# Rescheduling the first half of the forgetting-attention value projection, from filler work into a block between the lead-in score slots

A Trainium2 kernel in Tile, reviewed for correctness before it was run.

## The reference

~~~python
import jax, jax.numpy as jnp
from jax import lax
import numpy as np
D_MODEL = 1024
BATCH = 1
SEQ = 1024
DEPTH = 1
N_MEM = 256
D_MIX = D_MODEL
ML_HEADS = 4
ML_DH = D_MIX // 2 // ML_HEADS
ML_W = ML_HEADS * ML_DH
ML_CHUNK = 64
CONV_W = 4
FX_HEADS = 8
FX_DH = (D_MIX - ML_W) // FX_HEADS
FX_W = FX_HEADS * FX_DH
Q_BLOCK = 128
X_HEADS = 4
X_DH = D_MODEL // X_HEADS
D_FF = 4 * D_MODEL
EPS = 1e-6
IN_SIZES = (2 * ML_W, ML_W, ML_W, ML_HEADS, ML_HEADS, FX_W, FX_W, FX_W, FX_HEADS)
IN_COLS = 4 * ML_W + 2 * ML_HEADS + 3 * FX_W + FX_HEADS
kernel_name = "hymba_mlstm_fox_hybrid"
def rmsnorm(x, g):
    xf = x.astype(jnp.float32)
    y = xf * lax.rsqrt(jnp.mean(xf * xf, axis=-1, keepdims=True) + EPS)
    return (y * g.astype(jnp.float32)).astype(x.dtype)
def causal_conv(u, w, b):
    S = u.shape[1]
    up = jnp.pad(u, ((0, 0), (CONV_W - 1, 0), (0, 0)))
    out = b
    for j in range(CONV_W):
        out = out + up[:, j:j + S] * w[j]
    return out
def mlstm_chunkwise(q, k, v, ig, lf):
    B, S, H, dh = q.shape
    nc = S // ML_CHUNK
    k = k * (dh ** -0.5)
    def to_chunks(t):
        t = t.reshape((B, nc, ML_CHUNK) + t.shape[2:])
        return jnp.moveaxis(t, (1, 3), (0, 2))
    causal = jnp.tril(jnp.ones((ML_CHUNK, ML_CHUNK), dtype=bool))
    def body(carry, xs):
        C, n, m = carry
        qc, kc, vc, ic, fc = xs
        b = jnp.cumsum(fc, axis=-1)
        g = b[..., -1]
        dmat = b[..., :, None] - b[..., None, :] + ic[..., None, :]
        dmat = jnp.where(causal, dmat, -jnp.inf)
        m_inter = b + m[..., None]
        m_t = jnp.maximum(m_inter, jnp.max(dmat, axis=-1))
        scores = jnp.einsum('bhtd,bhsd->bhts', qc, kc) * jnp.exp(dmat - m_t[..., None])
        inter = jnp.exp(m_inter - m_t)
        num = (jnp.einsum('bhts,bhsd->bhtd', scores, vc)
               + inter[..., None] * jnp.einsum('bhed,bhtd->bhte', C, qc))
        den = scores.sum(-1) + inter * jnp.einsum('bhd,bhtd->bht', n, qc)
        h = num / jnp.maximum(jnp.abs(den), jnp.exp(-m_t))[..., None]
        a = g[..., None] - b + ic
        m_new = jnp.maximum(g + m, jnp.max(a, axis=-1))
        decay = jnp.exp(g + m - m_new)
        wa = jnp.exp(a - m_new[..., None])
        C_new = decay[..., None, None] * C + jnp.einsum('bhs,bhse,bhsd->bhed', wa, vc, kc)
        n_new = decay[..., None] * n + jnp.einsum('bhs,bhsd->bhd', wa, kc)
        return (C_new, n_new, m_new), h
    init = (jnp.zeros((B, H, dh, dh), jnp.float32), jnp.zeros((B, H, dh), jnp.float32),
            jnp.zeros((B, H), jnp.float32))
    _, hs = lax.scan(body, init, (to_chunks(q), to_chunks(k), to_chunks(v), to_chunks(ig), to_chunks(lf)))
    hs = jnp.moveaxis(hs, (0, 2), (1, 3))
    return hs.reshape(B, S, H, dh)
def forgetting_attention(q, k, v, lf):
    B, S, H, dh = q.shape
    nb = S // Q_BLOCK
    cT = jnp.cumsum(lf, axis=1).transpose(0, 2, 1)
    qb = q.reshape(B, nb, Q_BLOCK, H, dh).transpose(1, 0, 2, 3, 4)
    cb = cT.reshape(B, H, nb, Q_BLOCK).transpose(2, 0, 1, 3)
    kpos = jnp.arange(S)
    scale = dh ** -0.5
    def block(args):
        qi, ci, blk = args
        qpos = blk * Q_BLOCK + jnp.arange(Q_BLOCK)
        s = jnp.einsum('bqhd,bkhd->bhqk', qi, k, preferred_element_type=jnp.float32) * scale
        s = s + (ci[..., :, None] - cT[..., None, :])
        s = jnp.where(qpos[:, None] >= kpos[None, :], s, -jnp.inf)
        p = jax.nn.softmax(s, axis=-1)
        return jnp.einsum('bhqk,bkhd->bqhd', p.astype(v.dtype), v)
    out = lax.map(block, (qb, cb, jnp.arange(nb)))
    return out.transpose(1, 0, 2, 3, 4).reshape(B, S, H, dh)
def cross_attention(h, memn, w_q, w_kv, w_o):
    B, S, D = h.shape
    M = memn.shape[1]
    q = (h @ w_q).reshape(B, S, X_HEADS, X_DH)
    k, v = jnp.split(memn @ w_kv, 2, axis=-1)
    k = k.reshape(B, M, X_HEADS, X_DH)
    v = v.reshape(B, M, X_HEADS, X_DH)
    s = jnp.einsum('bqhd,bmhd->bhqm', q, k, preferred_element_type=jnp.float32) * (X_DH ** -0.5)
    p = jax.nn.softmax(s, axis=-1)
    o = jnp.einsum('bhqm,bmhd->bqhd', p.astype(v.dtype), v).reshape(B, S, D)
    return o @ w_o
def setup_inputs(seed: int = 0) -> dict:
    key = jax.random.key(seed)
    ks = jax.random.split(key, 24)
    f32 = jnp.float32
    def w(k, shape, fan_in):
        return jax.random.normal(k, shape, f32) * (fan_in ** -0.5)
    def gain(k, shape):
        return 1.0 + 0.1 * jax.random.normal(k, shape, f32)
    def small(k, shape):
        return 0.01 * jax.random.normal(k, shape, f32)
    return {
        "x": jax.random.normal(ks[0], (BATCH, SEQ, D_MODEL), f32),
        "mem": jax.random.normal(ks[1], (BATCH, N_MEM, D_MODEL), f32),
        "ln1": gain(ks[2], (DEPTH, D_MODEL)),
        "w_in": w(ks[3], (DEPTH, D_MODEL, IN_COLS), D_MODEL),
        "ml_conv_w": w(ks[4], (DEPTH, CONV_W, 2 * ML_W), CONV_W),
        "ml_conv_b": small(ks[5], (DEPTH, 2 * ML_W)),
        "ml_b_i": small(ks[6], (DEPTH, ML_HEADS)),
        "ml_b_f": 3.0 + 0.1 * jax.random.normal(ks[7], (DEPTH, ML_HEADS), f32),
        "ml_norm": gain(ks[8], (DEPTH, ML_W)),
        "fx_b_f": 3.0 + 0.1 * jax.random.normal(ks[9], (DEPTH, FX_HEADS), f32),
        "w_out": w(ks[10], (DEPTH, D_MIX, D_MODEL), D_MIX),
        "ln_x": gain(ks[11], (DEPTH, D_MODEL)),
        "ln_mem": gain(ks[12], (DEPTH, D_MODEL)),
        "w_xq": w(ks[13], (DEPTH, D_MODEL, D_MODEL), D_MODEL),
        "w_xkv": w(ks[14], (DEPTH, D_MODEL, 2 * D_MODEL), D_MODEL),
        "w_xo": w(ks[15], (DEPTH, D_MODEL, D_MODEL), D_MODEL),
        "ln2": gain(ks[16], (DEPTH, D_MODEL)),
        "w_ff1": w(ks[17], (DEPTH, D_MODEL, D_FF), D_MODEL),
        "w_ff2": w(ks[18], (DEPTH, D_FF, D_MODEL), D_FF),
        "ln_f": gain(ks[19], (D_MODEL,)),
    }
def reference(x, mem, ln1, w_in, ml_conv_w, ml_conv_b, ml_b_i, ml_b_f, ml_norm, fx_b_f, w_out,
              ln_x, ln_mem, w_xq, w_xkv, w_xo, ln2, w_ff1, w_ff2, ln_f):
    B, S, _ = x.shape
    splits = [int(v) for v in np.cumsum(IN_SIZES)[:-1]]
    for l in range(DEPTH):
        h = rmsnorm(x, ln1[l])
        z = h @ w_in[l]
        ml_qk, ml_v, ml_o, ml_i, ml_f, fx_q, fx_k, fx_v, fx_f = jnp.split(z, splits, axis=-1)
        ml_qk = jax.nn.silu(causal_conv(ml_qk, ml_conv_w[l], ml_conv_b[l]))
        mq, mk = jnp.split(ml_qk.astype(jnp.float32), 2, axis=-1)
        mq = mq.reshape(B, S, ML_HEADS, ML_DH)
        mk = mk.reshape(B, S, ML_HEADS, ML_DH)
        mv = ml_v.astype(jnp.float32).reshape(B, S, ML_HEADS, ML_DH)
        ig = ml_i.astype(jnp.float32) + ml_b_i[l].astype(jnp.float32)
        lf = jax.nn.log_sigmoid(ml_f.astype(jnp.float32) + ml_b_f[l].astype(jnp.float32))
        mh = mlstm_chunkwise(mq, mk, mv, ig, lf)
        mh = mh * lax.rsqrt(jnp.mean(mh * mh, axis=-1, keepdims=True) + EPS)
        mh = mh * ml_norm[l].astype(jnp.float32).reshape(ML_HEADS, ML_DH)
        ml_out = (mh.reshape(B, S, ML_W) * jax.nn.sigmoid(ml_o.astype(jnp.float32))).astype(x.dtype)
        fq = fx_q.reshape(B, S, FX_HEADS, FX_DH)
        fk = fx_k.reshape(B, S, FX_HEADS, FX_DH)
        fv = fx_v.reshape(B, S, FX_HEADS, FX_DH)
        flf = jax.nn.log_sigmoid(fx_f.astype(jnp.float32) + fx_b_f[l].astype(jnp.float32))
        fx_out = forgetting_attention(fq, fk, fv, flf).reshape(B, S, FX_W)
        x = x + jnp.concatenate([ml_out, fx_out], axis=-1) @ w_out[l]
        x = x + cross_attention(rmsnorm(x, ln_x[l]), rmsnorm(mem, ln_mem[l]), w_xq[l], w_xkv[l], w_xo[l])
        u = jax.nn.relu(rmsnorm(x, ln2[l]) @ w_ff1[l])
        x = x + (u * u) @ w_ff2[l]
    return rmsnorm(x, ln_f)
_drawn_inputs = setup_inputs
def setup_inputs(seed=0):
    import zlib
    import numpy as np
    out = dict(_drawn_inputs(seed))
    spreads = {}
    factors = {'ml_conv_b': 8.0,
     'ml_b_i': 64.0,
     'ml_b_f': 30.192,
     'fx_b_f': 31.696,
     'ln_x': 5.23,
     'ln_mem': 3.704}
    for name, (base, spread) in spreads.items():
        noise = np.random.default_rng([zlib.crc32(name.encode()), seed]).standard_normal(out[name].shape)
        drawn = base * np.exp(spread * noise) if base else spread * noise
        out[name] = __import__('jax').numpy.asarray(drawn.astype(out[name].dtype))
    for name, factor in factors.items():
        out[name] = (out[name] * factor).astype(out[name].dtype)
    return out
~~~

## The kernel before

This version passed the check below.

Parts that the change does not touch are left out, as marked.

~~~python
from contextlib import ExitStack, contextmanager
import numpy as np
import concourse.bass as bass
import concourse.tile as tile
from concourse import mybir
from concourse._compat import with_exitstack
F32 = mybir.dt.float32
F32R = mybir.dt.float32r
AF = mybir.ActivationFunctionType
ALU = mybir.AluOpType
PSUM = bass.MemoryType.PSUM
DRAM = bass.MemoryType.DRAM
COMPUTE = (mybir.EngineType.PE, mybir.EngineType.Activation, mybir.EngineType.DVE, mybir.EngineType.Pool)
P = 128
T = 1024
TH = 512
D = 1024
KT = D // P
NM = 256
MLH = 4
FXH = 8
FXD = 64
XH = 4
DFF = 4096
KX = 1
CA, CB = {0: (2, 2), 1: (1, 2), 2: (1, 4)}[KX]
EPS = 1e-6
BIG = 1e30
# ... lines 29 to 35 left out
def hybrid_layer(ctx: ExitStack, tc: tile.TileContext, a: dict, out: bass.AP):
    nc = tc.nc
    v, s, g = nc.vector, nc.scalar, nc.gpsimd
    pool = ctx.enter_context(tc.tile_pool(name="sb", bufs=1))
    psum = ctx.enter_context(tc.tile_pool(name="ps", bufs=1, space=PSUM))
    dram = ctx.enter_context(tc.tile_pool(name="dr", bufs=1, space=DRAM))
# ... lines 42 to 45 left out
    def sb(tag, shape, bufs, dt=F32):
        return pool.tile(shape, dt, tag=tag, name=name(tag), bufs=bufs)
# ... lines 48 to 52 left out
    BUFS = dict(a=1, b=2, c=2, d=2, e=2, f=2, p=2, y=1)
# ... lines 54 to 62 left out
    PBUFS = dict(sc=3, mm=1, m2=1, tp=2, ov=1)
    def ps_tile(tag):
        return psum.tile([P, 512], F32, tag=tag, name=name(tag), bufs=PBUFS[tag])
# ... lines 66 to 77 left out
    def const(n, shape, dt=F32):
        return pool.tile(shape, dt, tag=n, name=n, bufs=1)
# ... lines 80 to 93 left out
    vec = const("vec", [P, a["vec"].shape[1]])
    def split(hi, lo, src, scale=None):
        if scale is None:
            s.activation(hi, src, AF.Copy)
            return v.tensor_tensor(out=lo, in0=src, in1=hi.bitcast(F32), op=ALU.subtract)
# ... lines 99 to 104 left out
    def in_order():
        traced = nc.cur_bb.bb.instructions
        last = traced[-1]
        yield
        start = next(k for k in reversed(range(len(traced))) if traced[k] is last) + 1
        for i in traced[start:]:
            if i.engine not in COMPUTE:
                continue
            if i.engine in last_of:
                tc.add_manual_dep(
# ... lines 115 to 130 left out
    def weight_parts(raw):
# ... lines 132 to 135 left out
        return hi, lo
    def mm3(ps, w, x, first, last, more=False):
        nc.tensor.matmul(ps, w[1], x[0], start=first, stop=False, skip_group_check=more)
        nc.tensor.matmul(ps, w[0], x[1], start=False, stop=False, skip_group_check=more)
        nc.tensor.matmul(ps, w[0], x[0], start=False, stop=last, skip_group_check=more)
    def both(pair, f):
        return f(pair[0]), f(pair[1])
    def rsqrt_guess(out_, sums, scale, n, over=None):
        var = col("var", n)
        if over is None:
            v.tensor_scalar(out=var, in0=sums, scalar1=scale, scalar2=EPS, op0=ALU.mult, op1=ALU.add)
        else:
# ... lines 148 to 162 left out
    def spread(ps, cols, n):
        for t in range(n):
            nc.tensor.matmul(ps[:, t * P : (t + 1) * P], cols[:, t : t + 1].broadcast_to([P, P]), ident, start=True, stop=True)
    def sum_cols(ps, src, n):
        for t in range(n):
            nc.tensor.matmul(ps[:, t : t + 1], src[:, t * P : (t + 1) * P], ones, start=True, stop=True)
    def square_sum(acc, x, first, by=s, add=v):
        sq = acc if first else w2("c")[:, : x.shape[-1]]
# ... lines 171 to 174 left out
        if not first:
            add.tensor_tensor(out=acc, in0=sq, in1=acc, op=ALU.add)
    def rsqrt_sums(acc, r, nt, parts=1, bank=None, over=None, how=rsqrt_cols):
        ps = (bank or ov_)()
        for t in range(nt):
# ... lines 180 to 183 left out
    rowd = dram.tile([4, T], F32, name="rowd")
    def to_row(dst, cols, n, at, bank=None):
        ps = (bank or ov_)()
        nc.tensor.transpose(ps[:n, :P], cols, ident)
        s.activation(dst[:n, :P], ps[:n, :P], AF.Copy)
        load(at.rearrange("o (t q) -> (o t) q", t=n), dst[:n, :P])
        w = min(dst.shape[1], n * P)
        return load(dst, at[:, :w].broadcast_to([P, w]))
    row = const("row", [P, T])
    rcol = const("rcol", [P, 8])
    def proj(w, x, tiles, kn=KT, order=None, into=None):
        wv = both(w, lambda t: t.rearrange("p (k c) -> p k c", k=kn))
        for half, n in order or [(hf, n) for n in range(tiles) for hf in range(2)]:
            ps = mm() if into is None else into
            for k in range(kn):
                mm3(ps, both(wv, lambda t: t[:, k, n * P : (n + 1) * P]), both(x[half], lambda t: t[:, k]), k == 0, k == kn - 1)
            yield n, half, ps
    VEC = {}
# ... lines 202 to 205 left out
    kxd = dram.tile([XH, P, 2, 2, NM], F32, name="kxd")
    vxd = dram.tile([XH, P, 2, 2, NM], F32, name="vxd")
    hmd = dram.tile([P, 2, KT, NM], F32, name="hmd")
# ... lines 209 to 256 left out
    GC = 16
    WV = 256 + GC
# ... lines 259 to 272 left out
    def cut_gates(i):
        w = both(ws[i], lambda z: z[:, :, 256:])
        split(*w, wg_raw[:, 3 * i : min(3 * i + 3, KT)])
    wide = [w4() for _ in range(3)]
    pairs_ = lambda hf, k: (xa, xb)[hf][:, k - 1 : k + 1].rearrange("p a b -> p (a b)")
# ... lines 278 to 282 left out
    GW = 12
    z, e, q, lf = (small[:, i:j].rearrange("p (t c) -> p t c", c=c) for i, j, c in ((0, 128, GC), (128, 224, GW), (224, 320, GW), (320, 416, GW)))
    def first_sink(hf, t):
        ps = tiles[hf][t]
        mv_sink(4 * hf + t, 0, ps[:, :256])
        v.tensor_scalar(out=z[:, 4 * hf + t], in0=ps[:, 256:], scalar1=rcol[:, 4 * hf + t : 4 * hf + t + 1], scalar2=None, op0=ALU.mult)
    with in_order():
        for k in range(KT):
# ... lines 291 to 333 left out
    for to, n_, b in ((0, 4, "b_i"), (4, GW, "b_f")):
        nc.tensor.matmul(ps[:, to : to + n_], vec[:, VEC[b] : VEC[b] + 1].broadcast_to([P, P]), ident[:, 0:n_], start=True, stop=True)
    v.tensor_tensor(out=z, in0=z, in1=ps[:, :GC].rearrange("p (o c) -> p o c", o=1).broadcast_to([P, 8, GC]), op=ALU.add)
    zf = z[:, :, 4:]
# ... lines 338 to 342 left out
    for c in poly[2:]:
        v.scalar_tensor_tensor(out=q, in0=q, scalar=c, in1=e, op0=ALU.add, op1=ALU.mult)
    v.scalar_tensor_tensor(out=lf, in0=zf, scalar=0.0, in1=q, op0=ALU.min, op1=ALU.subtract)
    steps, cum, rel, run = (t[:GW] for t in quarters())
    on = w4((GW, T))
    g.memset(on, 1.0)
    rows = dram.tile([MLH, T], F32, name="rows")
    left = dram.tile([MLH, TH], F32, name="left")
    gcol = const("gcol", [P, 8, MLH])
    emc = const("emc", [P, 8, MLH])
    decay = dram.tile([2, 2, GW, T], F32, name="decay")
    def gate_rows():
# ... lines 355 to 365 left out
        for hf in range(2):
            c = slice(hf * TH, hf * TH + TH)
            v.tensor_tensor(out=rel[0:MLH, c], in0=ips[hf][:MLH], in1=cum[0:MLH, c], op=ALU.subtract)
        v.tensor_tensor_scan(out=run[0:MLH], data0=rel[0:MLH], data1=rel[0:MLH], initial=0.0, op0=ALU.max, op1=ALU.max)
        top = steps
        v.tensor_tensor(out=top[0:MLH], in0=cum[0:MLH], in1=run[0:MLH], op=ALU.add)
        neg = on
        v.tensor_scalar(out=neg[0:MLH], in0=run[0:MLH], scalar1=-1.0, scalar2=None, op0=ALU.mult)
        load(rows, neg[0:MLH])
        w = run[0:MLH, 0:TH]
        s.activation(w, rel[0:MLH, 0:TH], AF.Exp, bias=neg[0:MLH, TH - 1 : TH])
        load(left, w)
    def gate_cols():
# ... lines 379 to 384 left out
        for sign in range(2):
            split(cut[0], cut[1], cum, 1.0 - 2.0 * sign)
            for p_ in range(2):
                load(decay[sign, p_], cut[p_].bitcast(F32))
    def token_major(w_src, sink, cs=(0, 1), between={}):
        for c in cs:
            ws = [both(weights(w_src[c, i]), lambda t: t.rearrange("p (k c) -> p k c", k=4)) for i in range(2)]
# ... lines 392 to 416 left out
    def carried(hd, y):
# ... lines 418 to 436 left out
        hi, lo = c2[:, 0:P], c2[:, P:]
        v.tensor_scalar(out=n_, in0=n_, scalar1=0.5, scalar2=None, op0=ALU.mult)
        v.tensor_scalar(out=m1, in0=m0, scalar1=-1.0, scalar2=None, op0=ALU.mult)
        split(hi, lo, c32)
        return m1, (hi, lo), n_
    def carry(hd, q, y, m1, c, n_):
# ... lines 443 to 445 left out
        ps = mm()
        mm3(ps, c, both(q, lambda t: t[:, TH:]), True, True)
        num, den = w2("f"), w2("b")
        v.tensor_tensor(out=num, in0=ps, in1=e, op=ALU.mult)
        v.scalar_tensor_tensor(out=den, in0=y[:, TH:], scalar=n_, in1=e, op0=ALU.mult, op1=ALU.mult)
        return num, den
    mix = dram.tile([2, 2, P, KT, TH], F32, name="mix")
    facd = dram.tile([MLH, T], F32, name="facd")
    def ml_head(hd, q, k, og, num1, den1):
# ... lines 455 to 458 left out
        for hf in range(2):
# ... lines 460 to 464 left out
            for j in range(4 * hf, last + 1):
                d0 = j - 4 * hf
                c0 = min(d0 * P, 256)
                sp = sc()
                ks = both(k, lambda z: z[:, j * P : (j + 1) * P])
                mm3(sp[:, c0:], ks, both(q, lambda z: z[:, hf * TH + c0 : hf * TH + TH]), True, True)
                wt = acc if j == 0 else w2("c")
                s.activation(wt[:, c0:], nmb[:, c0:], AF.Exp, bias=gcol[:, j, hd : hd + 1])
# ... lines 473 to 495 left out
            nums.append(nsb)
        v.tensor_tensor(out=dens, in0=dens, in1=emc[:, :, hd], op=ALU.max)
        rd = col("rd", 8)
        v.reciprocal(rd, dens)
# ... lines 500 to 519 left out
    fqk = dram.tile([2, 2, 4, P, T], F32, name="fqk")
# ... lines 521 to 529 left out
    fvd = dram.tile([FXH, P, 8, 2 * FXD], F32, name="fvd")
    def fv_sink(t, c, ps):
        o = rotate("b", "p", "c").bitcast(F32R).rearrange("p (h e c) -> p h e c", h=4, e=2)
        split(o[:, :, 0], o[:, :, 1], ps.rearrange("p (h c) -> p h c", h=4), rcol[:, t : t + 1])
        load(fvd[4 * c : 4 * c + 4, :, t].rearrange("h p c -> p h c"), o.bitcast(F32).rearrange("p h e c -> p h (e c)"))
    closing = iter(())
    def ml_project(hd):
        qk = quarters(F32R) if hd % 2 else [w4(dt=F32R) for _ in range(4)]
        q, k = qk[:2], qk[2:]
        yk = conv_silu(MLH + hd, *k)
        next(closing, None)
        fx_project(0, hd)
        next(closing, None)
        state = carried(hd, yk)
        next(closing, None)
        yq = conv_silu(hd, *q)
        fx_project(1, hd)
# ... lines 547 to 554 left out
    turn[0] = 0
    token_major(a["w_mv"], mv_sink, (1,), {2: row_first, 4: gate_rows})
    gate_cols()
    banks[:] = ["mm", "tp", "m2", "tp"]
    closing = mem_prepare()
    ready = ml_project(0)
    for hd in range(MLH):
        closing = ml_head(hd, *ready)
        next(closing)
        if hd < MLH - 1:
            ready = ml_project(hd + 1)
# ... lines 566 to 587 left out
    def mask():
        while masks:
            nc.tensor.matmul(masks.pop(0), identb, causal, start=False, stop=True)
    class Tile:
        def __init__(self, hd, i, pt):
            self.hd, self.i, self.pt = hd, i, pt
            self.wid = (i + 1) * P
            step = 384 if self.wid == 640 else TH
            self.parts = [(c0, min(c0 + step, self.wid)) for c0 in range(0, self.wid, step)]
            self.mxs, self.dens = col("mx", 2), col("den", 2)
            self.ps = []
        def score(self, e):
            qs, kh, qs2, kl = (stacks[self.hd % 2][:, i] for i in range(4))
            it = slice(self.i * P, self.wid)
            c0, c1 = self.parts[e]
            c2 = max(c1, c0 + 256)
            sp = sc()
            nc.tensor.matmul(sp[:, : c2 - c0], qs2[:, it], kl[:, c0:c2], start=True, stop=False)
            nc.tensor.matmul(sp[:, : c2 - c0], qs[:, it], kh[:, c0:c2], start=False, stop=c1 < self.wid)
            if c1 == self.wid:
                masks.append(sp[:, c1 - c0 - P : c1 - c0])
            self.ps.append(sp[:, : c1 - c0])
        def top(self, e):
            v.tensor_reduce(out=self.mxs[:, e : e + 1], in_=self.ps[e], axis=mybir.AxisListType.X, op=ALU.max, negate=True)
            if e:
                v.tensor_tensor(out=self.mxs[:, 1:2], in0=self.mxs[:, 0:1], in1=self.mxs[:, 1:2], op=ALU.min)
        def exp(self, e):
            s.activation(self.pt[:, slice(*self.parts[e])], self.ps[e], AF.Exp, bias=self.mxs[:, e : e + 1], accum_out=self.dens[:, e : e + 1])
# ... lines 616 to 626 left out
    class Values:
        def __init__(self, hd, hf, j, pts, fv, ov):
            self.hd, self.hf, self.j, self.pts, self.fv, self.ov = hd, hf, j, pts, fv, ov
            self.d0 = max(0, j - 4 * hf)
            self.last = j == 4 * hf + 3
        def turn(self):
# ... lines 633 to 649 left out
        def add(self):
            c0 = min(self.d0 * P, 256)
            for t in self.p[::-1]:
                nc.tensor.matmul(self.ov[:, c0:], self.fv[:, self.j], t[:, c0:], start=self.j == 0 and t is self.p[1], stop=self.last and t is self.p[0])
    om = {}
    def fx_close(hd, hf, ov):
        if hd % 2 == 0:
            om[hf] = w2("f")
        rng = slice(hd % 2 * FXD, hd % 2 * FXD + FXD)
        t = w2("c")
        s.activation(t[0:FXD], ov[FXD:], AF.Copy)
        v.tensor_tensor(out=om[hf][rng], in0=ov[0:FXD], in1=t[0:FXD], op=ALU.add)
    def fx_store(hd, hf):
        hi, lo = w2("y", dt=F32R), om[hf].bitcast(F32R)
        split(hi, lo, om[hf])
        load(mix[hf, 0, :, MLH + hd // 2], hi.bitcast(F32))
        load(mix[hf, 1, :, MLH + hd // 2], lo.bitcast(F32))
    rooms = {}
    def score_parts():
        for hd in range(FXH):
            for hf in range(2):
                if hf:
                    t = act(F32).rearrange("p a b -> p (a b)").rearrange("p (i c) -> p i c", i=4)
                    rooms[hd, hf] = [t[:, d, : (5 + d) * P] for d in range(4)]
                else:
                    t = [w4((P, 2, TH)) for _ in range(2)]
                    rooms[hd, hf] = [t[d // 2][:, d % 2, : (1 + d) * P] for d in range(4)]
                for d in range(4):
                    x = Tile(hd, 4 * hf + d, rooms[hd, hf][d])
                    for e in range(len(x.parts)):
                        yield x, e
            if hd + 2 < FXH:
                fx_load(hd + 2)
    def fv_load(hd):
        t = w4((P, 8, P), F32R)
        load(t.bitcast(F32), fvd[hd])
        return t
    def value_steps():
        fvs = {0: fv_load(0)}
        for hd in range(FXH):
            for hf in range(2):
                ov = ov_()
                for j in range(4 * hf + 4):
                    yield Values(hd, hf, j, rooms[hd, hf], fvs[hd], ov)
                del rooms[hd, hf]
                if hf == 0 and hd + 1 < FXH:
                    fvs[hd + 1] = fv_load(hd + 1)
            del fvs[hd]
    x1d = dram.tile([2, P, KT, TH], F32, name="x1d")
    def mix_load(k0, k1, hf):
        t = act().rearrange("p (e k) c -> p e k c", e=2)
        for p_ in range(2):
            load(t[:, p_, : k1 - k0].bitcast(F32), mix[hf, p_, :, k0:k1])
        return [(t[:, 0, k], t[:, 1, k]) for k in range(k1 - k0)]
    def mix_tile(k, hf):
        t = z4()[:, :T].bitcast(F32R).rearrange("p (e c) -> p e c", e=2)
        for p_ in range(2):
            load(t[:, p_].bitcast(F32), mix[hf, p_, :, k])
        return t[:, 0], t[:, 1]
    def out_proj(w_src, src, hf, sink):
        kn = len(src)
        per = w_src.shape[2] // (kn * P)
        for n in range(KT):
            if n % per == 0:
                w = both(weights(w_src[n // per], kn * per * P), lambda t: t.rearrange("p (k c) -> p k c", k=kn))
            at_ = n % per * P
            ps = mm()
            for k in range(kn):
                mm3(ps, both(w, lambda t: t[:, k, at_ : at_ + P]), src[k], k == 0, k == kn - 1)
            sink(n, hf, ps)
    late = []
    def token_unit(c):
        def run(ws):
            ws = [both(w, lambda t: t.rearrange("p (k c) -> p k c", k=4)) for w in ws]
            for t in range(8):
                hf, tt = divmod(t, 4)
                ps = mm()[:, :256]
                for k in range(KT):
                    x = both(h[hf], lambda z: z[:, k, tt * P : (tt + 1) * P])
                    mm3(ps, x, both(ws[k // 4], lambda z: z[:, k % 4]), k == 0, k == KT - 1)
                    yield 1.5, k == KT - 1, lambda t=t, ps=ps: fv_sink(t, c, ps)
        return [a["w_fv"][c, i] for i in range(2)], run
    def key_unit(n):
        def run(ws):
            w = both(ws[0], lambda t: t.rearrange("p (k c) -> p k c", k=KT))
            ps = mm()
            for k in range(KT):
                mm3(ps[:, :NM], both(w, lambda t: t[:, k]), (hm[:, 0, k], hm[:, 1, k]), k == 0, k == KT - 1)
                yield 1.5, k == KT - 1, lambda: sink(ps)
        def sink(ps):
            t = rotate("p", "a").rearrange("p (e c) -> p e c", e=2)
            v.tensor_tensor(out=t[:, 1], in0=ps[:, :NM], in1=row_m, op=ALU.mult)
            def store():
                split(t[:, 0].bitcast(F32R), t[:, 1].bitcast(F32R), t[:, 1])
                load(kxd[n // 2, :, :, n % 2], t)
            return store
        return [a["w_xk"][n]], run
    def value_unit(hd):
        def run(ws):
            ws = [both(w, lambda t: t.rearrange("p (k c) -> p k c", k=4)) for w in ws]
            for t in range(2):
                ps = mm()[:, :NM]
                for k in range(KT):
                    x = (hm[:, 0, k, t * P : (t + 1) * P], hm[:, 1, k, t * P : (t + 1) * P])
                    mm3(ps, x, both(ws[k // 4], lambda z: z[:, k % 4]), k == 0, k == KT - 1)
                    yield 1.5, k == KT - 1, lambda: sink(t, ps)
        def sink(t, ps):
            o = rotate("p", "a").bitcast(F32R).rearrange("p (e c) -> p e c", e=2)
            split(o[:, 0], o[:, 1], ps, rcol_m[:, t : t + 1])
            load(vxd[hd, :, :, t], o.bitcast(F32))
        return [a["w_xv"][hd, i] for i in range(2)], run
    mixes = {}
    def out_unit(hf, n):
        def run(ws):
            if n == 0 and hf == 0 or n == 4 and hf == 0:
                mixes[n // 4] = mix_load(0, MLH, n // 4) + [mix_tile(k, n // 4) for k in range(MLH, MLH + KX)]
            x = rotate("p", "b", "a", "p", "b")
            load(x, a["x"][:, n, hf * TH : hf * TH + TH])
            w = both(ws[0], lambda t: t.rearrange("p (k c) -> p k c", k=MLH + KX))
            ps = mm()
            for k in range(MLH + KX):
                mm3(ps, both(w, lambda t: t[:, k]), mixes[hf][k], k == 0, k == MLH + KX - 1)
                yield 3.0, k == MLH + KX - 1, lambda: sink(x, ps)
        def sink(x, ps):
            v.tensor_tensor(out=x, in0=ps, in1=x, op=ALU.add)
            load(x1d[hf, :, n], x)
        return [a["w_out_a"][n]], run
    units = [token_unit(c) for c in range(2)]
    for n in range(XH):
        units += [key_unit(2 * n), value_unit(n), key_unit(2 * n + 1)]
    units += [out_unit(hf, n) for hf in range(2) for n in range(KT)]
    sources = [(u, src) for u, (srcs, _) in enumerate(units) for src in srcs]
    raws_, cuts_, halves = [], {}, [0]
    def raw_load():
        n = len(raws_)
        if n < len(sources):
            src = sources[n][1]
            raw = sb("wr", [P, 1024], 2)[:, : src.shape[-1]]
            last_raw[:] = [load(raw, src)]
            raws_.append(raw)
    def cut_half():
        n, e = divmod(halves[0], 2)
        raw = raws_[n]
        c = raw.shape[-1]
        if e == 0:
            cuts_.setdefault(sources[n][0], []).append(tuple(sb(t, [P, 1024], 3, F32R)[:, :c] for t in ("wh", "wl")))
        hi, lo = cuts_[sources[n][0]][-1]
        c = slice(e * c // 2, (e + 1) * c // 2)
        s.activation(hi[:, c], raw[:, c], AF.Copy)
        (v if e else g).tensor_tensor(out=lo[:, c], in0=raw[:, c], in1=hi[:, c].bitcast(F32), op=ALU.subtract)
        halves[0] += 1
        if e:
            raw_load()
    def cut_for(u, most=99):
        while most and halves[0] < 2 * len(sources) and sources[halves[0] // 2][0] <= u:
            cut_half()
            most -= 1
    now = [0]
    def filler():
        for u, (srcs, run) in enumerate(units):
            now[0] = u
            cut_for(u)
            yield from run(cuts_.pop(u))
    parts, steps_, fill = score_parts(), value_steps(), filler()
    scored, exped, adds, ended = [], [], [], []
    spent = [0.0]
    LAG, LEAD_ = 2, 13
    stores, topped = [], []
    def slot(values, until):
        with in_order():
            todo_ = late[:]
            late.clear()
            closing = bool(ended)
            while ended:
                fx_close(*ended[0])
                hd, hf, _ = ended.pop(0)
                if hd % 2:
                    stores.append((hd, hf, True))
            x = next(steps_, None) if values else None
            if x:
                x.turn()
            mask()
            while adds and not closing and len(adds) >= (LAG if x else 1):
                y = adds.pop(0)
                y.add()
                if y.last:
                    ended.append((y.hd, y.hf, y.ov))
                    break
            tops = scored[:]
            scored.clear()
            for t, e in tops:
                t.top(e)
            if x:
                x.cut()
                adds.append(x)
            exps = topped[:]
            topped[:] = tops
            for t, e in exps:
                t.exp(e)
            while exped:
                exped.pop(0).scale()
            exped.extend(t for t, e in exps if e == len(t.parts) - 1)
            fx_step()
            part = next(parts, None)
            if part:
                part[0].score(part[1])
                scored.append(part)
            late.extend(filter(None, [f() for f in todo_]))
            if stores and stores[0][2]:
                stores[0] = (*stores[0][:2], False)
            elif stores:
                fx_store(*stores.pop(0)[:2])
            while spent[0] < until:
                step = next(fill, None)
                if step is None:
                    break
                spent[0] += step[0]
                if step[1]:
                    late.append(step[2])
                    break
            n, e = divmod(halves[0], 2)
            if until and n < len(sources) and (e or sum(u >= now[0] for u, _ in sources[:n]) < 3):
                cut_half()
        return x
    fx_load(0)
    fx_load(1)
    while coming:
        fx_step()
    raw_load()
    raw_load()
    EXTRA = 16 - LEAD_ - 1
    TOKEN, RATE, DELAY = 12.0, 3.6, 3
    for i in range(LEAD_):
        slot(False, TOKEN * (i + 1))
        if i in (1, 6, 11):
            next(closing, None)
    n = 0
    while slot(True, TOKEN * min(LEAD_ + n + 1, 16) + max(n - EXTRA - DELAY, 0) * RATE):
        if n == EXTRA:
            hm = act().rearrange("p a b -> p (a b)").rearrange("p (e k c) -> p e k c", e=2, k=KT)
            load(hm.bitcast(F32), hmd)
            banks[:] = ["mm", "m2"]
        n += 1
    while adds or late or ended or stores:
        n += 1
        slot(False, 16 * TOKEN + (n - EXTRA - DELAY) * RATE)
    for step in fill:
        n, e = divmod(halves[0], 2)
        if n < len(sources) and (e or sum(u >= now[0] for u, _ in sources[:n]) < 3):
            cut_half()
        if step[1]:
            (step[2]() or (lambda: None))()
    banks[:] = ["mm", "tp", "m2", "tp"]
    mix_fx = [mix_load(MLH + KX, KT, 0)]
    h2 = []
    mix_done = []
    for hf in range(2):
        hi, lo = act(), act()
        acc = w2("b")
        def full_sink(n, hf, ps):
            t = rotate("p", "d", "e")
            with tc.issue_after(last_raw[0].ins):
                got = load(t, x1d[hf, :, n])
            if hf == 0 and n == 1:
                with tc.issue_after(got.ins):
                    mix_fx.append(mix_load(MLH + KX, KT, 1))
            v.tensor_tensor(out=t, in0=ps, in1=t, op=ALU.add)
            done = load(x1d[hf, :, n], t)
            split(hi[:, n], lo[:, n], t, vec[:, VEC["ln_x"] + n :][:, 0:1])
            square_sum(acc, t, n == 0)
            if hf == 1 and n == KT - 3:
                mix_done.append(done)
            if hf and n == 2:
                rsqrt_sums(acc0, rcol[:, 0:4], 4)
            if hf and n == 4:
                row_second(0)
        def row_second(hf):
            at = slice(hf * TH, hf * TH + TH)
            to_row(row[:, at], rcol[:, 4 * hf : 4 * hf + 4], 4, rowd[2:3, at])
        out_proj(a["w_out_b"], mix_fx[hf], hf, full_sink)
        h2.append((hi, lo))
        acc0 = acc
    def cross_head(hd, hf, oh, ol):
        q = []
        for kk in range(2):
            t = [rotate(*tags).bitcast(F32R) for tags in ((("b",), ("c",)), (("p",), ("a", "y")))[kk]]
            for _, _, ps in proj(weights(a["w_xq"][2 * hd + kk]), h2, 1, order=[(hf, 0)], into=ps_tile(("mm", "m2")[kk])):
                split(*t, ps, 1.0 / 16.0)
            q.append(t)
        kx, vx = w4(dt=F32R), w4(dt=F32R)
        with tc.issue_after(mix_done[0].ins):
            load(kx.bitcast(F32), kxd[hd].rearrange("p e k c -> p (e k c)"))
            load(vx.bitcast(F32), vxd[hd].rearrange("p e m c -> p (e m c)"))
        kx, vx = (t.rearrange("p (e k c) -> p e k c", e=2, k=2) for t in (kx, vx))
        vx_parts = (vx[:, 0], vx[:, 1])
        pts = [(w2("d", dt=F32R), w2("e", dt=F32R)) for _ in range(2)]
        pr = z4()[:, :T].rearrange("p (i c) -> p i c", i=4)
        den, rden, mxc = col("den", 4), col("rden", 4), col("mx", 4)
        sps = [sc().rearrange("p (i c) -> p i c", i=2) for _ in range(2)]
        for i in range(4):
            sp = sps[i // 2]
            for kk in range(2):
                mm3(sp[:, i % 2], both(q[kk], lambda z: z[:, i * P : (i + 1) * P]), (kx[:, 0, kk], kx[:, 1, kk]), kk == 0, kk == 1)
            if i % 2:
                v.tensor_reduce(out=mxc[:, i - 1 : i + 1], in_=sp, axis=mybir.AxisListType.X, op=ALU.max, negate=True)
                v.tensor_tensor(out=mxc[:, i - 1 : i + 1], in0=mxc[:, i - 1 : i + 1], in1=rcol[:, 4 * hf + i - 1 : 4 * hf + i + 1], op=ALU.mult)
        for i in range(4):
            s.activation(pr[:, i], sps[i // 2][:, i % 2], AF.Exp, bias=mxc[:, i : i + 1], scale=rcol[:, 4 * hf + i : 4 * hf + i + 1], accum_out=den[:, i : i + 1])
        v.reciprocal(rden, den)
        for i in range(4):
            g.tensor_scalar(out=pr[:, i], in0=pr[:, i], scalar1=rden[:, i : i + 1], scalar2=1.0, op0=ALU.mult, op1=ALU.mult)
        yield
        for m in range(2):
            ps = tp()
            for i in range(4):
                nc.tensor.transpose(ps[:, i * P : (i + 1) * P], pr[:, i, m * P : (m + 1) * P], ident)
            split(*pts[m], ps)
        for kk in range(2):
            n = 2 * hd + kk
            ov = ov_()
            for m in range(2):
                mm3(ov, both(vx_parts, lambda z: z[:, m, kk * P : (kk + 1) * P]), pts[m], m == 0, m == 1)
            split(oh[:, n], ol[:, n], ov)
    x2d = dram.tile([P, KT // 2, 2, 2, TH], F32, name="x2d")
    ys, free = [[], []], []
    def y_next(hf):
        if not free:
            n = len(ys[0]) + len(ys[1])
            if n < 10:
                x = w4()
                free.extend((x[:, :TH], x[:, TH:]))
            else:
                free.append(w2("def"[(n - 10) % 3]))
        ys[hf].append(free.pop(0))
    NB = 8
    ORDER = ("11", "t1", "t3", "t2", "21", "t4", "22")
    right = [dram.tile([7, P, 2, 2, TH], F32, name=f"right{b}") for b in range(NB - 1)]
    plain = dram.tile([4, P, 2, 2, TH], F32, name="plain")
    cycle = ("sc", "mm", "tp", "sc", "m2", "tp", "sc", "ov")
    def bank():
        turn[0] += 1
        return ps_tile(cycle[turn[0] % 8])
    def sub(out_, x, y, by=v):
        by.tensor_tensor(out=out_, in0=x, in1=y, op=ALU.subtract)
    def h_tile():
        t = act()
        return t[:, 0:4], t[:, 4:8]
    H = {}
    def raw_pair(p_, n0, n1):
        raws = [sb("wr", [P, 1024], 2) if p_ % 2 else z4()[:, :1024] for _ in range(2)]
        for raw, n in zip(raws, (n0, n1)):
            load(raw, a["w_ff1"][n])
        return raws
    todo = [(b, k, 4 * b + k, 4 * b + 2 + k) for b in range(NB) for k in range(2)]
    cuts = {}
    def left_up(p_, group):
        if group == 0:
            raws[p_] = raw_pair(p_, *todo[p_][2:])
        r1, r2 = raws[p_]
        x11, x12, x21, x22 = r1[:, :TH], r1[:, TH:], r2[:, :TH], r2[:, TH:]
        hi, lo = (sb(t, [P, 1024], 3, F32R) for t in ("wh", "wl"))
        if group < 2:
            split(hi, lo, (r1, r2)[group])
        else:
            for c, x in ((slice(0, TH), x12), (slice(TH, 2 * TH), thirds.pop(p_))):
                split(hi[:, c], lo[:, c], x)
        if group == 0:
            h22, l22 = (w2(t, dt=F32R) for t in ("bc" if p_ else "ay"))
            split(h22, l22, x22)
            cuts[p_, 4] = both((h22, l22), lambda t: t.rearrange("p (k c) -> p k c", k=4))
            by = g if p_ > 1 else v
# ... lines 1021 to 1030 left out
    RIGHTS = {1: "11", 2: "21", 5: "t1", 6: "t2", 3: "22", 7: "t3", 4: "t4"}
    NP = len(todo)
# ... lines 1033 to 1037 left out
    GROUP = {1: 0, 2: 0, 5: 1, 6: 1, 7: 2, 3: 2}
# ... lines 1039 to 1043 left out
    LEAD = 5
    def prepare(at):
        while prep and first[prep[0]] <= at + LEAD:
            left_up(*prep.pop(0))
    def cut_h(c, hf, ks=range(4)):
# ... lines 1049 to 1077 left out
    for hf in range(2):
        oh, ol = act(), act()
        for hd in range(XH):
            steps = cross_head(hd, hf, oh, ol)
            next(steps)
            if hf and hd == XH - 1:
                for n in range(2):
# ... lines 1085 to 1119 left out
    class Pair:
# ... lines 1121 to 1125 left out
        def run(self, i, l):
# ... lines 1127 to 1131 left out
            for k in range(4):
                mm3(ps, both(l, lambda t: t[:, k]), both(r, lambda t: t[:, k]), i in (1, 5, 6) and k == 0, k == 3, True)
            u = self.u
            if i == 1:
# ... lines 1136 to 1187 left out
    def put_plain(k, pair):
        f = lambda i, hf: lambda: put([plain[2 * i + k, :, p_, hf] for p_ in range(2)], pair.u[f"{i + 1}{hf + 1}"])
        return [f(i, hf) for hf in range(2) for i in range(2)]
    after = [None]
    def left(src):
        q = sb("wr", [P, 1024], 2)
# ... lines 1194 to 1249 left out
    SEVEN = (1, 5, 7, 6, 2, 4, 3)
    def rights(b, at):
        t = act()
        n = min(2, 7 - at)
        for e in range(n):
            if at:
# ... lines 1256 to 1261 left out
    def split_whole():
        while whole:
            hi, lo = whole.pop(0)
            split(hi, lo, lo.bitcast(F32))
# ... lines 1266 to 1283 left out
    for at, (b, m) in enumerate(steps):
# ... lines 1285 to 1301 left out
        for i, of, y, op in ((1, 1, x22, ALU.add), (5, 5, x22, ALU.add), (7, 7, x22, ALU.add), (6, 6, x22, ALU.add), (2, 1, x11, ALU.add), (4, 5, x21, ALU.subtract), (3, 7, x12, ALU.subtract)):
# ... lines 1303 to 1305 left out
            for k in range(2):
                mm3(ps, both(now[i], lambda t: t[:, k]), both(r_now[i], lambda t: t[:, k]), of == i and k == 0, k == 1, True)
            v.tensor_tensor(out=y, in0=y, in1=ps, op=op)
        if b == NB - 2:
# ... lines 1310 to 1355 left out
    def part(at, hf, c0, c1):
# ... lines 1357 to 1360 left out
        for n in range(KT):
# ... lines 1362 to 1368 left out
            if n > 1:
                next(ending, None)
            if n == KT - 1 and parts == 2:
                s.activation(acc[:, wid:], y, AF.Square)
# ... lines 1373 to 1382 left out
def _layout(i):
# ... lines 1384 to 1391 left out
    quarters = lambda w: np.ascontiguousarray(w.reshape(2, 2, 128, -1, 2, 128)[[0, 0, 1, 1], :, :, :, [1, 0, 0, 1]].transpose(3, 2, 0, 1, 4)).reshape(-1, 128, 1024)
    pad = lambda x: np.pad(x, (0, 128 - x.size))[:, None]
    vec = np.concatenate(
        [vc(f(n).reshape(-1)) for n in ("ln1", "ln_x", "ln_mem", "ln2", "ln_f")]
# ... lines 1396 to 1400 left out
    return {
# ... lines 1402 to 1406 left out
        "w_mv": mov(part(1)),
        "w_fv": mov(part(7)),
        "w_out_a": stat(f("w_out")[0][: 128 * (MLH + KX)], 128 * CA),
        "w_out_b": stat(f("w_out")[0][128 * (MLH + KX) :], 128 * CB),
# ... lines 1411 to 1418 left out
def kernel(**inputs):
    import concourse.bacc as _bacc
    from concourse.bass_utils import run_bass_kernel_spmd as _run
    arrays = _layout(inputs)
    nc = _bacc.Bacc("TRN2", target_bir_lowering=False, num_devices=1)
    aps = {n: nc.dram_tensor(n, x.shape, mybir.dt.from_np(x.dtype), kind="ExternalInput").ap() for n, x in arrays.items()}
    out = nc.dram_tensor("out", [P, KT, T], F32, kind="ExternalOutput").ap()
    with tile.TileContext(nc, schedule_with_timeline_sim=True) as tc:
        hybrid_layer(tc, aps, out)
    r = _run(nc, [arrays], core_ids=[0])
# ... lines 1429 to 1431 left out
~~~

## The change

The value projection for forgetting heads 0 to 3 leaves the filler list and runs as one dense `token_major` pass just before score slot `START = 8`. The first eight lead-in slots then carry only scores and exponentials, and the filler begins at slot 8 with `token_unit(1)`. Token budgets, `EXTRA` and the drain budget are rebased so that the filler's later units keep their old positions. The middle step of the last mLSTM head's `closing` generator moves inside the new pass, through its `between` hook.

~~~diff
--- before.py
+++ after.py
@@ -773,9 +773,9 @@
         def sink(x, ps):
             v.tensor_tensor(out=x, in0=ps, in1=x, op=ALU.add)
             load(x1d[hf, :, n], x)
         return [a["w_out_a"][n]], run
-    units = [token_unit(c) for c in range(2)]
+    units = [token_unit(1)]
     for n in range(XH):
         units += [key_unit(2 * n), value_unit(n), key_unit(2 * n + 1)]
     units += [out_unit(hf, n) for hf in range(2) for n in range(KT)]
     sources = [(u, src) for u, (srcs, _) in enumerate(units) for src in srcs]
@@ -876,24 +876,27 @@
     while coming:
         fx_step()
     raw_load()
     raw_load()
-    EXTRA = 16 - LEAD_ - 1
+    START = 8
+    EXTRA = 8 + START - LEAD_ - 1
     TOKEN, RATE, DELAY = 12.0, 3.6, 3
     for i in range(LEAD_):
-        slot(False, TOKEN * (i + 1))
-        if i in (1, 6, 11):
+        if i == START:
+            token_major(a["w_fv"], fv_sink, (0,), {4: lambda: next(closing, None)})
+        slot(False, TOKEN * max(i - START + 1, 0))
+        if i in (1, 11):
             next(closing, None)
     n = 0
-    while slot(True, TOKEN * min(LEAD_ + n + 1, 16) + max(n - EXTRA - DELAY, 0) * RATE):
+    while slot(True, TOKEN * min(LEAD_ - START + n + 1, 8) + max(n - EXTRA - DELAY, 0) * RATE):
         if n == EXTRA:
             hm = act().rearrange("p a b -> p (a b)").rearrange("p (e k c) -> p e k c", e=2, k=KT)
             load(hm.bitcast(F32), hmd)
             banks[:] = ["mm", "m2"]
         n += 1
     while adds or late or ended or stores:
         n += 1
-        slot(False, 16 * TOKEN + (n - EXTRA - DELAY) * RATE)
+        slot(False, 8 * TOKEN + (n - EXTRA - DELAY) * RATE)
     for step in fill:
         n, e = divmod(halves[0], 2)
         if n < len(sources) and (e or sum(u >= now[0] for u, _ in sources[:n]) < 3):
             cut_half()
~~~

## The check

The check is the build for the chip, then a run in the instruction-level simulator with its race detector on. The run must end, and the outputs must be finite and agree with the reference within bounds. The ways it can end:

A. it passes
B. a data race: two accesses to the same memory (SBUF, PSUM or DRAM) that nothing orders, a PSUM bank conflict among them
C. a semaphore race: a wait that different increments can meet, or an increment or clear that is not ordered with a wait and can change what the wait sees
D. deadlock or hang: instructions wait on each other for ever, whether the build finds the cycle, the simulator stops, or the run times out
E. NaN or inf turns up in an output or on the way
F. wrong values: finite, but they differ from the reference by more than the check allows
G. a read of memory that was never written or still holds another tile's data, or an access out of bounds
H. the build refuses the kernel: no space, an operand or instruction that the hardware rules do not allow, or a check of the builder such as low-precision accumulation
I. the chip stops the program with an error

## The review, before the run

**Values in DRAM (`fvd`).** `fv_sink` with c = 0 writes heads 0–3. The first reader is `fv_load(0)`, which runs at the first `next(steps_)`, in slot 13. The new pass is traced before slot 8, so the write precedes the read. Heads 4–7 come from `token_unit(1)`, one row tile per slot over slots 8–15. `fv_load(4)` is traced only in head 3, around value step 40. Safe.

**Token arithmetic.** Each row tile is 8 steps of 1.5, or 12 = `TOKEN`. Eight tiles cost 96 = `8 * TOKEN`. The old budget was 16 tiles over slots 0–15; the new one is 8 tiles over slots 8–15. `EXTRA = 8 + 8 - 13 - 1 = 2`, as before, so `hm = act()` and the bank change come at the same slot. For i < 8 `until` is 0, so neither the filler nor the trailing `cut_half` runs. Safe.

**`closing`.** It still gets three steps: at slot 1, inside the pass, and at slot 11. The lambda sees the outer generator; the `closing` inside `slot` is local. Safe.

**Shapes and PSUM.** `token_unit` passes the sink 256 columns of `mm()`, and `w_fv` is laid out by `mov` like `w_mv`, which `token_major` already consumes. Each projection accumulates in a bank from `mm()`, with ordering generated automatically. No numeric change.

**Weight staging slots (least trust).** The two unchanged calls

`raw_load()` / `raw_load()`

stand before the loop. Each takes `sb("wr", [P, 1024], 2)`, so both `wr` slots hold sources 0 and 1. These are now `w_fv[1, 0]` and `w_fv[1, 1]`; call them A and B. Their only readers are the `cut_half` calls, and the first of those now happens in slot 8, because `until` is 0 earlier.

Before slot 8 the new `token_major` runs `both(weights(w_src[c, i]), ...)` for i = 0 and 1. Call its raws C and D. The body of `weights` is hidden. Every visible raw weight staging tile of this kind uses `wr` with two slots (`raw_load`, `raw_pair`, `left`), and the visible cuts in `cut_half` use `wh`/`wl` with three. `weights` followed by `weight_parts` most likely uses the same three tags.

Traced order per tag:

- `wr`: A, B, C, D, then the filler's next raw loads.
- `wh`/`wl`: C, D, then A, B.

C's load needs a `wr` slot, so it waits for A to be released. A is released only after both halves of its cut. The cut begins with `s.activation(hi[:, c], raw[:, c], AF.Copy)`, the first write of A's `wh` tile. Tiles of one tag are first written in code order, so A's `wh` must follow C's `wh`. C's `wh` needs C's raw data, which waits on A. The cycle closes:

C load → A released → A cut → C's `wh` written → C load.

A third slot in `wh` does not help, because the order within the tag blocks it, not the count. Reordering of ready work does not help either: nothing in the ring is ready.

In the old version `token_unit(0)` went through `cut_half` itself. `raw_load` order and cut order agreed, and no `weights` call came while the two raws were pending. The later `out_proj` and `cross_head` calls of `weights` come after the filler is drained and every raw is cut. The inserted call is the only one in the visible code that falls between `raw_load` and its cuts.

The one escape would be a `weights` that stages somewhere other than `wr` or cuts into tags other than `wh`/`wl`. Moving the two `raw_load()` calls after the new pass would remove the cycle.

**Races and uninitialised reads.** All accesses go through tracked tiles, so a missing order is unlikely to show up as a race. The expected form is a scheduler that cannot give C a slot during the build.

Chances: A 25%, B 2%, C 1%, D 64%, E 1%, F 2%, G 2%, H 3%, I 0%.

Forecast: D

## The result

The version deadlocked.

~~~text
DeadlockException: Deadlock detected!
Tile wr_527_3264 (needed by I-3265, InstDMACopy from kernel.py::129) is waiting for a slot of tag 'wr' of pool 'sb' (bufs=2); all of that tag's slots are held by wr_500_3187, wr_501_3189.
Tile act_608_3891 (needed by I-3892, InstDMACopy from kernel.py::893) is waiting for a slot of tag 'act' of pool 'sb' (bufs=7); all of that tag's slots are held by act_3_88, act_498_3162, act_499_3166, act_4_89, act_518_3234, act_5_90, act_6_91.
If the tiles on a line above must be live at the same time, raise bufs= for their tag or give some of them another tag.
  line 1429, in kernel: with tile.TileContext(nc, schedule_with_timeline_sim=True) as tc:
~~~

## The repair

A later version passed the same check. Against the failing version:

~~~diff
--- before.py
+++ after.py
@@ -869,26 +869,26 @@
                     break
             n, e = divmod(halves[0], 2)
             if until and n < len(sources) and (e or sum(u >= now[0] for u, _ in sources[:n]) < 3):
                 cut_half()
         return x
     fx_load(0)
     fx_load(1)
     while coming:
         fx_step()
-    raw_load()
-    raw_load()
     START = 8
     EXTRA = 8 + START - LEAD_ - 1
     TOKEN, RATE, DELAY = 12.0, 3.6, 3
     for i in range(LEAD_):
         if i == START:
             token_major(a["w_fv"], fv_sink, (0,), {4: lambda: next(closing, None)})
+            raw_load()
+            raw_load()
         slot(False, TOKEN * max(i - START + 1, 0))
         if i in (1, 11):
             next(closing, None)
     n = 0
     while slot(True, TOKEN * min(LEAD_ - START + n + 1, 8) + max(n - EXTRA - DELAY, 0) * RATE):
         if n == EXTRA:
             hm = act().rearrange("p a b -> p (a b)").rearrange("p (e k c) -> p e k c", e=2, k=KT)
             load(hm.bitcast(F32), hmd)
             banks[:] = ["mm", "m2"]
~~~

## Which parts matter

Each of these was run through the same check:

- only the part of the repair at lines 878 to 879 (from `raw_load()`) of the failing version: was refused by the build ("IndexError: list index out of range /   line 863, in slot: step = next(fill, None) /   line 811, in filler: cut_for(u)")
- only the part of the repair at lines 886 to 886 (from `slot(False, TOKEN * max(i - START + 1, 0))`) of the failing version: deadlocked, as before

## Why

The fault is a staging order and a use order that disagree on one two-slot tag. The two lines it turns on are unchanged ones, which the inserted pass now follows:

`raw_load()` / `raw_load()`

They stand before the loop. Each takes `sb("wr", [P, 1024], 2)`, so together they fill `wr` with the first two sources of the filler. After the change these are `w_fv[1, 0]` and `w_fv[1, 1]`. In code order the events are as follows.

1. The two early loads take both `wr` slots.
2. Slots 0 to 7 run with `until` equal to 0. `while spent[0] < until` is false at once and `if until and ...` is false, so no `cut_half` runs and neither raw is read.
3. Before slot 8, `token_major(a["w_fv"], fv_sink, (0,), ...)` calls `weights` for its own two raws.
4. Slot 8 starts the filler. `cut_for(0)` makes the first cuts, and only these let the early raws go.

The message fits this line by line. The holders `wr_500_3187` and `wr_501_3189` are consecutive tiles, made before the waiter `wr_527_3264`. The waiter's copy comes from `kernel.py::129`, in the left-out block just before `weight_parts`. The same message places `load(hm.bitcast(F32), hmd)` at its own line 893, not inside a load helper, so line 129 is not the load in `raw_load`. The waiter is thus most likely a load made through `weights`, the helper that `token_major` uses, and the holders are the two early raws.

A slot wait alone is no cycle, because the later cuts could still run first. Something must hold them behind the pass. The likely edge is the tags `wh` and `wl`. `cut_half` takes them for its cuts, and tiles of one tag are first written in code order. If `weights` cuts into the same tags, the pass's `wh` must be written before that of the early raws. That write needs a raw which cannot get a `wr` slot.

The second line of the message concerns `hm = act()`, taken in the later `while` loop at `n == EXTRA`. It comes after the stuck pass in code order. The repair changes neither that line nor the `act` count, and the build passes, so this wait is a consequence.

The repair moves both `raw_load()` calls to after `token_major`, still before slot 8. Now both tags are taken in the same order: the pass's raws first, then the filler's. Nothing needs the filler's raws earlier. This cures the fault; it does not hide it from the check.

The runs of parts show that both edits are needed.

- Removing the early calls alone fails while tracing, with "IndexError: list index out of range" reached through `cut_for(u)`. `raws_` is empty when `cut_half` reads `raws_[n]`. That run stops before scheduling, so it says nothing on the deadlock.
- Adding the later calls alone deadlocks as before, because the early raws still hold `wr`.

Not settled: the body of `weights` is left out, so the `wh`/`wl` edge is inferred. Most of `token_major` is left out too, so an order that `in_order()` puts between the pass and the cuts in `slot` is not ruled out. Which operations keep the seven `act` tiles alive is also not shown. More `wr` slots, as the message suggests, might also break the cycle, if space allows (not run).

## On a chip

Nothing reaches the chip: the exception is raised in the build, at `with tile.TileContext(nc, schedule_with_timeline_sim=True) as tc:`, and no program results. The objection is still real: if the inferred edge holds, no order that keeps the first writes of each tag in code order fits the slots. The Trainium skill's page "Debugging Trainium Hangs" lists an unsatisfiable set of dependencies or waits among the causes of a kernel-level hang.

## The review in hindsight

The review chose the right letter for the cause the tool reports. The deciding step was listing the traced order per tag: "`wr`: A, B, C, D" against "`wh`/`wl`: C, D, then A, B". It got there by noting that `until` is 0 before slot 8, so the first cut had moved behind the inserted `weights` calls while the two prefetches had stayed in place. It also named the move that repaired the kernel.

It marked the one gap honestly: `weights` is left out, and a different staging or cut tag was "the one escape". The message all but closes that gap for `wr`; for `wh`/`wl` the order remains an inference.

One supporting claim was too strong: "Every visible raw weight staging tile of this kind uses `wr` with two slots". `raw_pair` reads `sb("wr", [P, 1024], 2) if p_ % 2 else z4()[:, :1024]`, so its even pairs stage elsewhere. The conclusion did not depend on that.

The review did not foresee the second waiter, `hm` on tag `act`, but that wait follows from the first.

## What to carry to other kernels

When work is inserted ahead of a consumer, look for prefetches issued earlier that already hold every slot of a tag the new work also needs. Write out, for each shared tag, the order in which tiles are taken and the order in which they are released; if the inserted work must take a slot before the holder's reader can run, the build deadlocks. Move the prefetch together with its consumer: here, adding the later loads while keeping the early ones still deadlocked. Of several waiters in such a message, start with the earliest in code order, since later ones can be consequences.
